# A change to a kernel

A Trainium2 kernel in raw Bass. Each change is traced through the code before it is run; then its result is given, and at the end why.

## The inputs

From the reference program:

~~~python
D_MODEL = 1024
BATCH = 1
SEQ = 256
DEPTH = 1
N_META = 16
NORM_EPS = 1e-6
DA_HEADS = 8
DA_HEAD_DIM = 64
DA_V_DIM = 2 * DA_HEAD_DIM
DA_QK = DA_HEADS * 2 * DA_HEAD_DIM
DA_V = DA_HEADS * DA_V_DIM
Q_BLOCK = 128
ALIBI_SLOPES = tuple(2.0 ** (-8.0 * (h + 1) / DA_HEADS) for h in range(DA_HEADS))
DN_HEADS = 8
DN_HEAD_DIM = 128
DN_QK = DN_HEADS * DN_HEAD_DIM
DN_V = DN_HEADS * DN_HEAD_DIM
DN_CONV = 4
DN_CHUNK = 64
N_GROUPS = 4
EXPERTS_PER_GROUP = 8
N_EXPERTS = N_GROUPS * EXPERTS_PER_GROUP
D_EXPERT = 256
TOP_K = 2
IN_SIZES = (DA_QK, DA_QK, DA_V, DN_QK, DN_QK, DN_V, DN_V, DN_HEADS, DN_HEADS, D_MODEL, D_MODEL)
IN_OFFSETS = tuple(int(s) for s in np.cumsum(IN_SIZES)[:-1])
W_IN_COLS = int(sum(IN_SIZES))
kernel_name = "hybrid_diffattn_gdn_hmoe_block"
F32 = jnp.float32
~~~

The reference program's inputs, by name, type and shape:

~~~text
x: float32 [1, 256, 1024]
meta_tokens: float32 [16, 1024]
norm1_w: float32 [1, 1024]
w_in: float32 [1, 1024, 9232]
lambda_q1: float32 [1, 64]
lambda_k1: float32 [1, 64]
lambda_q2: float32 [1, 64]
lambda_k2: float32 [1, 64]
da_subln_w: float32 [1, 128]
dn_conv_w: float32 [1, 4, 3072]
dn_A_log: float32 [1, 8]
dn_dt_bias: float32 [1, 8]
dn_norm_w: float32 [1, 128]
w_branch_attn: float32 [1, 1024, 1024]
w_branch_dn: float32 [1, 1024, 1024]
w_out: float32 [1, 1024, 1024]
norm2_w: float32 [1, 1024]
router_group_w: float32 [1, 1024, 4]
router_group_b: float32 [1, 4]
router_expert_w: float32 [1, 1024, 32]
router_expert_b: float32 [1, 32]
expert_w_gate: float32 [1, 32, 1024, 256]
expert_w_up: float32 [1, 32, 1024, 256]
expert_w_down: float32 [1, 32, 256, 1024]
final_norm_w: float32 [1024]
~~~

## The kernel

This version passes the check below. Parts that the changes do not touch are left out, as marked.

~~~python
from contextlib import ExitStack
import math
import concourse.bass as bass
from concourse import mybir
# ... lines 5 to 10 stand in the diff
TT = SEQ // P
H = 8
SCALE = 64 ** -0.5
LAMBDA_INIT = 0.8 - 0.6 * math.exp(-0.3 * 0)
EPS = 1e-6
NEG = -1e30
CONV = 4
N_GROUPS, PER_GROUP, N_EXPERTS, D_EXPERT = 4, 8, 32, 256
EPB = 4
N_BATCH = N_EXPERTS // EPB
CAP = P // EPB
UNIT = 2048
SLOTS = 12
NEXTRA = 4
NSS = 3 * H
# ... lines 26 to 30 left out
AX = mybir.AxisListType.X
# ... lines 32 to 36 left out
SPLIT = [n for n, (kind, _) in enumerate(TILES) if kind not in ("ya", "out")]
# ... lines 38 to 43 left out
def hybrid_block(nc, x, meta_tokens, norm1_w, w_in, lambda_q1, lambda_k1, lambda_q2, lambda_k2, da_subln_w,
# ... lines 45 to 47 left out
    with ExitStack() as ctx:
# ... lines 49 to 53 left out
        bank = [ctx.enter_context(nc.psum_tensor(f"bank{i}", [P, 512], F32)) for i in range(8)]
# ... lines 55 to 61 left out
                return ap.rearrange("p (a b c) -> p a b c", b=shape[1], c=shape[2])
            return ap
        def rounded(name, start, a, b, kind=F32R):
            t = nc.alloc_sbuf_tensor_at(name, [P, a * b], kind, offset=base + 4 * start)
            return t[:, :].rearrange("p (a b) -> p a b", b=b)
        def new(*shape):
            start = top[0]
            top[0] += math.prod(shape)
            assert top[0] <= FLOATS, top[0]
            return at(start, *shape)
        ring = new(SLOTS, UNIT)
        w_hi = [rounded(f"w_hi{i}", (TSLOTS + i) * UNIT, NC, P) for i in range(NSPLIT)]
        w_lo = [rounded(f"w_lo{i}", (TSLOTS + i) * UNIT + D, NC, P) for i in range(NSPLIT)]
        spare = (TSLOTS + NSPLIT) * UNIT
# ... lines 76 to 82 stand in the diff
        c_rs, c_mean_eps = new(1), new(1)
        slot_no = new(CAP)
        keep4, keep32 = new(TT, 4), new(TT, 32)
        const = new(4)
        c_eps, c_one = (const[:, i:i + 1] for i in range(2))
        vec = new(P)
        lam_in, lam = new(4, 64), new(8)
        ssq, rstd = new(4), new(4)
        NCOL = 2 * H + 1
        blog, alog, dtb, eA, beta, g, sp, tmp17 = (new(NCOL) for _ in range(8))
        gc2 = new(2, NCOL)
        egc, begc, kdec, egt, ngc, nbeta = (new(NCOL) for _ in range(6))
        ba_meta = new(16)
        mx, rsum, rinv, nmax = (new(2, 2) for _ in range(4))
# ... lines 97 to 103 left out
        dv_tok, dvT_meta, dkT_meta = new(TT, H, P), new(H, META), new(H, META)
# ... lines 105 to 128 left out
        NB = 8
        work = [[new(4, P) for _ in range(NB)] for _ in range(2)]
# ... lines 131 to 182 left out
        dn_pe = [sem("dn_pe_a"), sem("dn_pe_b")]
# ... lines 184 to 212 left out
        def split_source(eng, q):
            n = SPLIT[q]
            u, half = divmod(n, 2)
# ... lines 216 to 218 left out
            return unit(u)[:, :, half * P:(half + 1) * P]
        def split_high(q):
            nc.scalar.activation(w_hi[q % NSPLIT], split_source(nc.scalar, q), ACT.Copy).then_inc(w_hi_ready, 1)
        def split_low(q):
            src = split_source(nc.vector, q)
            nc.vector.wait_ge(w_hi_ready, q + 1)
            nc.vector.tensor_tensor(w_lo[q % NSPLIT], src, w_hi[q % NSPLIT].bitcast(F32), ALU.subtract).then_inc(w_lo_ready, 1)
# ... lines 226 to 230 left out
        def row(v, n):
            return v.rearrange("a n -> (a n)").unsqueeze(0).broadcast_to([P, n])
# ... lines 233 to 238 left out
        TOKENS = [slice(META + t * P, META + (t + 1) * P) for t in range(TT)] + [slice(0, META)]
# ... lines 240 to 254 left out
        def merge_rows(a, width):
            return a.unsqueeze(2).broadcast_to([P, a.shape[1], width])
        TR = []
        for h in range(H):
            TR.append(("v", h))
        for m in range(SLOTS_A):
            if 2 <= m < ATT_UNITS + 2:
                TR.append(("w", m - 2))
            if m >= 16 + 2 and m - 2 < 24:
                TR.append(("dv", m - 2 - 16))
        TR_NO = {k: i for i, k in enumerate(TR)}
        STEPS = ["s0", "s1", "s2", "s3", "s4", "s5", "s6", "s7", "x1", "t1", "x2", "t2", "x3", "t3", "w", "v", "o", "q"]
        META_STEPS = ["s0", "s1", "s2", "s3", "s4", "s5", "s6", "s7", "w", "m"]
        DN = [("meta", 0, s) for s in META_STEPS]
        for t in range(TT):
            for s in STEPS:
                DN += [(t, 0, s), (t, 1, s)]
        WORKS = {
# ... lines 273 to 285 stand in the diff
                return t == 0
            return s in WORKS[engine]
        def done(engine, key, before=False):
            chain = [k for k in DN if k[1] == key[1]]
            upto = chain.index(key) + (0 if before else 1)
            return sum(works(engine, k) for k in chain[:upto])
        def wait_step(eng, engine, key, before=False):
            sems = {"pe": dn_pe, "dve": dn_dve, "act": dn_act, "pool": dn_pool}[engine]
            n = done(engine, key, before)
            if n:
                eng.wait_ge(sems[key[1]], n)
        every, first_half, rest = slice(None), slice(0, H // 2), slice(H // 2, H)
        RESULTS = [[(every, every, slice(0, SEQ - P)), (every, first_half, slice(SEQ - P, SEQ))],
                   [(every, rest, slice(SEQ - P, SEQ))]]
        AFTER = 4
        filler = list(range(FIRST["dq"] + SLOTS_A, FIRST["yd"] - AFTER))
        after = list(range(FIRST["yd"] - AFTER, FIRST["yd"]))
        MIX_ORDER = []
        groups = [[k] for k in DN if k[0] == "meta"]
        pairs = [k for k in DN if k[0] != "meta"]
# ... lines 306 to 333 left out
        def _(sp):
# ... lines 335 to 422 left out
        def _(pool):
            n_step = [0]
            def link(ins):
                n_step[0] += 1
                ins.then_inc(pool_step, 1)
                pool.wait_ge(pool_step, n_step[0])
# ... lines 429 to 431 left out
            link(pool.memset(ones, 1.0))
            select(ident, ones, [[-1, P]], ALU.is_equal, 0.0, 0, 1).then_inc(ident_ready, 1)
            pool.memset(c_eps, EPS)
            pool.memset(one_of, 0.0)
            for keep in (keep4, keep32):
                link(pool.memset(keep, 1.0))
                pool.memset(keep[:, :, 0:1], 0.0)
            pool.memset(c_rs, 0.0)
            pool.memset(c_one, 1.0)
            link(pool.memset(causal_add, 0.0))
            select(tri, ones, [[1, P]], ALU.is_ge, 0.0, 0, -1)
            select(strict, ones, [[1, P]], ALU.is_gt, 0.0, 0, -1)
            link(select(causal_add, causal_add, [[1, P]], ALU.is_ge, NEG, 0, -1))
            def blocks(dst, src, size, fill=0.0):
                v = dst.rearrange("p (b s) -> p b s", s=size)
                w = src.rearrange("p (b s) -> p b s", s=size)
                link(select(v, w, [[-size, P // size], [0, size]], ALU.is_ge, fill, 0, 1))
                link(select(v, v, [[size, P // size], [0, size]], ALU.is_ge, fill, size - 1, -1))
# ... lines 450 to 460 stand in the diff
            pool.iota(slot_no.bitcast(I32), [[1, CAP]], base=0, channel_multiplier=0)
            for t in range(TT):
                pool.iota(dist[:, t, :].bitcast(I32), [[1, L]], base=-(META + t * P), channel_multiplier=-1)
            pool.memset(v_meta, 0.0)
            pool.memset(rs_rows, 0.0)
            for i in range(2):
                pool.memset(wT[:, i, 0, :], 0.0)
            for i in range(2):
                pool.memset(cbuf[:, i, 0:CONV - 1], 0.0)
            pool.memset(one_of[:, P - 1:P], 1.0)
            link(select(c_rs, c_rs, [[0, 1]], ALU.is_ge, -0.5 * math.log(P), -H, 1))
            link(select(c_mean_eps, c_eps, [[0, 1]], ALU.is_ge, EPS * P, 2 * H - 1, -1))
            link(select(c_rs, c_rs, [[0, 1]], ALU.is_ge, 0.5 * math.log(P) + math.log(1.0 - LAMBDA_INIT), 2 * H - 1, -1))
            link(pool.memset(rsum, 0.0))
# ... lines 475 to 480 left out
                h, t = divmod(i, TT)
                b = i % NPREP
                if i == 0:
                    pool.wait_ge(const_ready, 1)
                if i >= NPREP:
                    pool.wait_ge(biased, i - NPREP + 1)
                nk = META + (t + 1) * P
                pool.tensor_scalar(bias[:, b, 0:nk], dist[:, t, 0:nk], 2.0 ** (-(h + 1)) / SCALE, 0.0,
                                   ALU.mult, ALU.add).then_inc(bias_ready, 1)
            for i in range(ATT_UNITS):
                att_prep(i)
            def dn(t, c, s):
                if not works("pool", (t, c, s)):
                    return
# ... lines 495 to 511 stand in the diff
                last.then_inc(dn_pool[c], 1)
            for what, arg in BEHIND:
                if what == "dn":
                    dn(*arg)
            pool.wait_ge(norms_in, 16 * 6)
            pool.wait_ge(lgT_ps, 1)
            for t in range(TT):
                pool.wait_ge(u2_scaled, t + 1)
                pool.tensor_tensor(u2[:, t, :].rearrange("p (c q) -> p q c", c=NC),
                                   u2_scaled_tok[:, t, :].rearrange("p (q c) -> p q c", c=NC),
                                   norm2_b.rearrange("p (q c) -> p q c", c=NC), ALU.mult).then_inc(u2_ready, 1)
            pool.wait_ge(rank_ready, 1)
            pool.tensor_scalar(eq, rank, float(CAP), None, ALU.is_ge).then_inc(routed, 1)
            pool.wait_ge(routed, 1)
            pool.tensor_tensor(ovf, eq, comb, ALU.mult).then_inc(ovf_ready, 1)
        @block.tensor
        def _(pe):
            pe.wait_ge(ident_ready, 1)
            for t in range(3):
                rows = P if t < TT else META
                pe.wait_ge(xn_ready, t + 1)
                for c in range(NC):
                    last = pe.transpose(bank[2 + 2 * t + c // 4][:, (c % 4) * P:(c % 4) * P + rows],
                                        xin[0:rows, t, c * P:(c + 1) * P], ident[0:rows, 0:rows])
                last.then_inc(xT_ready, 1)
                if t == 0:
                    pe.wait_ge(vec_in, 16 * 5)
                    pe.transpose(bank[0][:, 0:N_VEC], vec_rows[0:N_VEC, :], ident[0:N_VEC, 0:N_VEC]).then_inc(vec_T, 1)
            def ba_logit_products():
                pe.wait_ge(wba_in, 16)
                for t in range(3):
                    rows, c0 = (P, META + t * P) if t < TT else (META, 0)
                    for c in range(NC):
                        last = pe.matmul(bank[2][0:rows, 16 * t:16 * t + 16], uT[:, c, c0:c0 + rows], w_ba[:, c, :],
                                         start=(c == 0), stop=(c == NC - 1))
                last.then_inc(ba_ready, 1)
            def tile(n):
                kind, j = TILES[n]
                u, half = divmod(n, 2)
# ... lines 551 to 559 left out
                if kind == "ya":
                    if j == 0:
                        pe.wait_ge(qk_ready, NSS)
                    for c in range(NC):
                        last = pe.matmul(ps[:, 0:SEQ], unit(u)[:, c, half * P:(half + 1) * P], yaT[:, c, :],
# ... lines 565 to 587 left out
            def tr_values(h, key, src, with_meta):
                tr_free(key)
                if with_meta:
                    pe.transpose(bank[4][0:META, 0:P], src[:, 0:META], ident)
                for t in range(TT):
                    last = pe.transpose(bank[4][:, (t + 1) * P:(t + 2) * P], src[:, META + t * P:META + (t + 1) * P], ident)
# ... lines 594 to 609 left out
            for n in range(FIRST["aq"], FIRST["dq"]):
# ... lines 611 to 614 left out
                if n == FIRST["aq"] + 1:
                    pe.wait_ge(g_ready, 1)
                    real, own = slice(0, 2 * H), slice(2 * H, NCOL)
                    pe.matmul(bank[5][:, 0:16], tri, g[:, real], start=True, stop=True)
                    pe.matmul(bank[5][:, 16:17], tri16, g[:, own], start=True, stop=True)
                    pe.matmul(bank[5][:, 17:33], ones, g[:, real], start=True, stop=True)
                    pe.matmul(bank[5][:, 33:34], block16, g[:, own], start=True, stop=True).then_inc(gc_ready, 1)
            def att_scores(i):
# ... lines 623 to 627 left out
                for m in range(2):
                    half = slice(64 * m, 64 * m + 64)
                    last = pe.matmul(bank[2 + m][:, 0:nk], aqT[half, h, t * P:(t + 1) * P], akT[half, h, 0:nk],
                                     start=True, stop=True, tile_position=(64 * m, 0))
                last.then_inc(scores_ready, 1)
            def att_turn(i):
# ... lines 634 to 637 left out
                pe.transpose(bank[4][0:META, 0:P], w[:, 0:META], ident)
                for k in range(t + 1):
                    last = pe.transpose(bank[4][:, (k + 1) * P:(k + 2) * P], w[:, META + k * P:META + (k + 1) * P], ident)
# ... lines 641 to 663 left out
            def spread(k):
# ... lines 665 to 672 left out
                pe.matmul(spread_bank(k)[:, 0:L], ident[:, SPREAD[k]:SPREAD[k] + 1].broadcast_to([P, P]), rs_rows,
# ... lines 674 to 692 left out
            def dn(t, c, s):
                w = work[c]
                X, Y, Z = (bank[2 + 3 * c + i][:, :].rearrange("p (h i) -> p h i", h=4) for i in range(3))
                n = 1 if t == "meta" else 4
# ... lines 697 to 701 left out
                    pe.wait_ge(gate_cols, 2)
                def each(o, lhsT, rhs, start=True, stop=True):
                    for h in range(n):
                        last = pe.matmul(o[:, h, :], lhsT(h), rhs(h), start=start, stop=stop)
                    return last
                if t == "meta":
                    kT = lambda h: dkT_meta.rearrange("p h i -> p (h i)")
                    vT = lambda h: dvT_meta.rearrange("p h i -> p (h i)")
                    col = lambda h: g[:, 2 * H:2 * H + 1]
                    lower = tri16
                else:
                    cols = slice(META + t * P, META + (t + 1) * P)
                    kT = lambda h: dkT[:, 4 * c + h, cols]
                    qT = lambda h: dqT[:, 4 * c + h, cols]
# ... lines 716 to 721 stand in the diff
                elif s == "s1":
                    for h in range(n):
                        last = pe.transpose(X[:, h, :], w[1][:, h, :], ident)
                    if t != "meta":
                        last = each(Z, kT, qT)
                elif s == "s2":
# ... lines 728 to 757 stand in the diff
                    else:
                        last = each(X, buf(2), buf(0))
                elif s == "m":
                    for half in range(2):
                        last = pe.matmul(bank[2 + half][:, :], w[7][:, 0, :], um[:, 4 * half:4 * half + 4, :],
                                         start=True, stop=True)
                elif s == "v":
                    for h in range(n):
                        pe.matmul(Z[:, h, :], w[0][:, h, :], w[4][:, h, :], start=True, stop=False)
                        last = pe.matmul(Z[:, h, :], w[6][:, h, :], S[:, 4 * c + h, :], start=False, stop=True)
                elif s == "o":
                    for h in range(n):
                        pe.matmul(Y[:, h, :], S[:, 4 * c + h, :], qT(h), start=True, stop=False)
                        last = pe.matmul(Y[:, h, :], w[5][:, h, :], w[3][:, h, :], start=False, stop=True)
                    if t < TT - 1:
                        last = each(X, buf(7), buf(5))
                elif s == "q":
                    last = pe.matmul(Z, ones, w[6], start=True, stop=True)
                last.then_inc(dn_pe[c], 1)
            for what, arg in MIX_ORDER:
# ... lines 778 to 781 left out
                else:
                    if arg == (0, 1, "s0"):
                        pe.wait_ge(qk_ready, NSS)
                        wait_step(pe, "dve", ("meta", 0, "m"))
                        wait_step(pe, "act", ("meta", 0, "m"))
# ... lines 787 to 789 left out
            def piece_turn(i):
# ... lines 791 to 793 left out
                for k in range(2):
                    for t in range(TT):
                        last = pe.transpose(bank[4 + i % 2][:, (2 * k + t) * P:(2 * k + t + 1) * P],
                                            h_tok[:, t, (2 * i + k) * P:(2 * i + k + 1) * P], ident)
# ... lines 798 to 805 left out
            def piece_seed(t, i):
                return pe.matmul(bank[2 * t + i // 2][:, (i % 2) * 256:(i % 2 + 1) * 256], ident,
# ... lines 808 to 821 left out
            for t in range(TT):
                last = pe.transpose(bank[6][:, 256 + 64 * t:256 + 64 * t + 36], lgT[0:36, t * P:(t + 1) * P], ident[0:36, 0:36])
# ... lines 824 to 829 left out
            pe.matmul(bank[7][:, 32:64], ones, asg[:, 0, :], start=True, stop=False)
            pe.matmul(bank[7][:, 32:64], strict, asg[:, 1, :], start=False, stop=True).then_inc(ranked, 1)
            pe.wait_ge(routed, 1)
            pe.matmul(bank[5][:, 0:TT * 32], ones, eq.rearrange("p t k -> p (t k)"), start=True, stop=True).then_inc(ov_sum, 1)
            pe.wait_ge(u2_ready, TT)
            def batch(pair, odd):
# ... lines 836 to 850 left out
                for c in range(NC):
                    for e in range(EPB):
                        last = pe.matmul(bank[4][CAP * e:CAP * (e + 1), :], xg[:, c, CAP * e:CAP * (e + 1)],
                                         gate_up(e, odd)[:, c], start=(c == 0), stop=(c == NC - 1),
                                         tile_position=(0, CAP * e))
# ... lines 856 to 858 left out
                for t in range(TT):
                    last = pe.transpose(bank[5][:, t * P:(t + 1) * P], pickw[:, t].rearrange("p e s -> p (e s)"), ident)
                last.then_inc(gathered, 1)
                pe.wait_ge(hid_ready, b + 1)
                for fc in range(2):
                    last = pe.transpose(bank[5][:, (2 + fc) * P:(3 + fc) * P], hid.rearrange("p (q c) -> p c q", c=2)[:, fc], ident)
# ... lines 865 to 868 left out
                for half in range(2):
                    for fc in range(2):
                        for e in range(EPB):
                            last = pe.matmul(bank[6 + half][CAP * e:CAP * (e + 1), :], hidT[:, fc, CAP * e:CAP * (e + 1)],
                                             down_of(e)[:, fc, half * 512:(half + 1) * 512], start=(fc == 0), stop=(fc == 1),
                                             tile_position=(0, CAP * e))
                    last.then_inc(down_used, 1)
                for half in range(2):
                    pe.wait_ge(down_a if half == 0 else down_d, b + 1)
                    for t in range(TT):
                        last = pe.matmul(bank[2 * t + half][:, :], pickT[:, t, :], dsb[:, half * 512:(half + 1) * 512],
# ... lines 880 to 885 left out
            with pe.If(beyond > 0):
                for s in (f_y, f_hT, f_sum):
                    pe.sem_inc(s, 1)
                for t in range(TT):
                    for c in range(NC):
                        last = pe.transpose(bank[4 + 2 * t + c // 4][:, (c % 4) * P:(c % 4 + 1) * P],
                                            u2[:, t, c * P:(c + 1) * P], ident)
                last.then_inc(f_u2T_ps, 1)
                pe.wait_ge(f_u2T, 1)
                with pe.Fori(0, N_EXPERTS) as e:
# ... lines 896 to 904 left out
                    for t in range(TT):
                        for half in range(2):
                            k = 2 * t + half
                            for fc in range(2):
                                last = pe.matmul(bank[5][:, :], fhT[:, fc, t * P:(t + 1) * P], f_down[:, fc, half * 512:(half + 1) * 512],
# ... lines 910 to 912 left out
                            last = pe.matmul(bank[k][:, :], ident, dsb[:, 0:512], start=False, stop=False, skip_group_check=True)
                            last.then_inc(f_sum, 1)
        @block.scalar
        def _(act):
# ... lines 917 to 923 left out
            def link(ins):
                n_step[0] += 1
                ins.then_inc(act_step, 1)
                act.wait_ge(act_step, n_step[0])
            act.wait_ge(x_in, 16 * 3)
            squares = at(zone, 3, D)
            for t in range(4):
                if t < 3:
                    rows = P if t < TT else META
                    act.activation(squares[0:rows, t, :], xin[0:rows, t, :], ACT.Square, accum_out=ssq[0:rows, t:t + 1]).then_inc(ssq_ready, 1)
                if t:
                    rows = P if t - 1 < TT else META
                    act.wait_ge(var_ready, t)
                    link(act.activation(rstd[0:rows, t - 1:t], ssq[0:rows, t - 1:t], ACT.Ln))
                    act.activation(rstd[0:rows, t - 1:t], rstd[0:rows, t - 1:t], ACT.Exp, scale=-0.5).then_inc(rstd_ready, 1)
            def decay_logs():
                act.wait_ge(ba_logits, 1)
                act.wait_ge(const_ready, 1)
                act.activation(beta, blog, ACT.Exp, scale=-1.0)
# ... lines 943 to 950 left out
            def tile_out(n):
# ... lines 952 to 956 left out
                if kind == "ak":
                    if j == 0:
                        act.wait_ge(uT_ready, 3)
                    last = act.activation(akT[:, j, :], ps[:, 0:L], ACT.Copy)
                elif kind == "av":
                    if j >= 2:
                        act.wait_ge(tr_ready, j - 1)
                    last = act.activation(vtmp[:, j % 2, :], ps[:, 0:L], ACT.Copy)
                elif kind == "aq":
                    last = act.activation(aqT[:, j, :], ps[:, 0:SEQ], ACT.Copy)
                elif kind in ("dq", "dk", "dv"):
# ... lines 968 to 970 left out
                    act.activation(cbuf[:, c % 2, CONV - 1:], ps[:, 0:L], ACT.Copy)
# ... lines 972 to 975 left out
                    last = act.activation(acc[:, c % NACC, :], ps[:, 0:L], ACT.Copy, scale=tap(CONV - 1, c))
                else:
# ... lines 978 to 980 left out
                    if kind == "gate":
                        act.activation(gx[:, k % 2, :], ps[:, 0:SEQ], ACT.Copy, scale=0.5)
                    last = act.activation(gs[:, k % 2, :], ps[:, 0:SEQ], ACT.Tanh, scale=0.5)
                last.then_inc(tile_copied, 1)
            def tr_out(key):
# ... lines 986 to 988 left out
                if kind == "v":
                    act.activation(v_meta[0:META, i, :], ps[0:META, 0, :], ACT.Copy)
                    last = act.activation(v_tok[:, :, i, :], ps[:, 1:3, :], ACT.Copy)
                elif kind == "dv":
                    last = act.activation(dv_tok[:, :, i, :], ps[:, 1:3, :], ACT.Copy)
                else:
# ... lines 995 to 997 left out
                    act.activation(wT[0:META, i % 2, 0, :], ps[0:META, 0, :], ACT.Copy)
                    last = act.activation(wT[:, i % 2, 1:2 + t, :], ps[:, 1:2 + t, :], ACT.Copy)
# ... lines 1000 to 1003 left out
            for t in range(3):
                act.wait_ge(uT_ready, t + 1)
                act.activation(uT_hi[:, :, TOKENS[t]], uT[:, :, TOKENS[t]], ACT.Copy).then_inc(u_hi, 1)
# ... lines 1007 to 1049 left out
            for m in range(SLOTS_A):
# ... lines 1051 to 1055 left out
                if 18 <= m < 26:
                    act.wait_ge(silu_ready, m - 2 + 1)
                    act.activation(dvT_meta[:, m - 18, :], acc[:, (m - 2) % NACC, 0:META], ACT.Copy)
                if 2 <= m < ATT_UNITS + 2:
                    tr_out(("w", m - 2))
                if 18 <= m < 26:
                    tr_out(("dv", m - 18))
                for q in splits_at(FIRST["dq"] + m):
                    split_high(q)
                if m < ATT_UNITS:
                    att_exp(m)
                if 4 <= m < ATT_UNITS + 4 and m % 2 == 0:
                    att_sq((m - 4) // 2)
                if m == 20:
                    roots()
            def dn(t, c, s):
                if not works("act", (t, c, s)):
                    return
# ... lines 1074 to 1079 stand in the diff
                if s == "s0":
                    act.wait_ge(dec_masked[c], {"meta": 1, 0: 2 - c, 1: 3 - c}[t])
                    if t != "meta":
                        act.activation(w[7][:, 0:n, :], X[:, 0:n, :], ACT.Exp)
                    for h in range(n):
# ... lines 1085 to 1101 stand in the diff
                    last = act.activation(w[5][:, 0:n, :], Z[:, 0:n, :], ACT.Copy)
                elif s == "m":
                    last = act.activation(S[:, 0:4, :], X, ACT.Copy)
                elif s == "o":
                    last = act.activation(w[6][:, 0:n, :], Y[:, 0:n, :], ACT.Square)
                elif s == "q":
                    link(act.activation(w[7][:, 0:n, :], Z[:, 0:n, :], ACT.Ln, scale=1.0 / P, bias=c_eps))
                    last = act.activation(w[7][:, 0:n, :], w[7][:, 0:n, :], ACT.Exp, scale=-0.5)
                last.then_inc(dn_act[c], 1)
            act.wait_ge(qk_ready, N_DN)
            for what, arg in BEHIND:
                if what == "split":
                    for q in splits_at(arg):
                        split_high(q)
# ... lines 1116 to 1119 left out
                elif what == "result":
                    wait_step(act, "pool", (TT - 1, arg, "q"))
                    for part in RESULTS[arg]:
                        last = act.activation(yd_hi[part], gateT[part], ACT.Copy)
# ... lines 1124 to 1130 left out
            act.dma_start(fnorm_b, final_norm_w.unsqueeze(0).broadcast_to([P, D])).then_inc(norms_in, 16)
# ... lines 1132 to 1151 left out
            for t in range(TT):
                act.activation(u2_scaled_tok[:, t, :], h_tok[:, t, :], ACT.Copy, scale=rstd[:, t:t + 1]).then_inc(u2_scaled, 1)
# ... lines 1154 to 1158 left out
            link(act.activation(junk[:, 0:TT * 32], bank[5][:, 0:TT * 32], ACT.Copy, accum_out=ovcnt[:, 0:1]))
            act.activation(ovi, ovcnt[:, 0:1], ACT.Copy).then_inc(ov_flag, 1)
            with act.Fori(0, N_BATCH) as b:
                act.wait_ge(gathered, b * 3 + 2)
                act.activation(xg[:, 0:4, :], bank[6][:, :].rearrange("p (c i) -> p c i", i=P), ACT.Copy).then_inc(xg_a, 1)
# ... lines 1164 to 1166 left out
                act.activation(dsb[:, 0:512], bank[6][:, :], ACT.Copy).then_inc(down_a, 1)
# ... lines 1168 to 1176 left out
            for t in range(TT):
                if t:
                    act.wait_ge(ssq3_ready, t)
                for half in range(2):
                    last = act.activation(junk[:, half * 512:(half + 1) * 512], bank[2 * t + half][:, :], ACT.Square,
                                          accum_out=sc[:, 8 + half, t:t + 1])
# ... lines 1183 to 1187 left out
        def _(dve):
            n_step = [0]
            def link(ins):
                n_step[0] += 1
                ins.then_inc(dve_step, 1)
                dve.wait_ge(dve_step, n_step[0])
            def mark(ins):
                n_step[0] += 1
                ins.then_inc(dve_step, 1)
            def follow():
                dve.wait_ge(dve_step, n_step[0])
            tt, ts, stt = dve.tensor_tensor, dve.tensor_scalar, dve.scalar_tensor_tensor
            for t in range(4):
                if t < 3:
                    rows = P if t < TT else META
                    dve.wait_ge(ssq_ready, t + 1)
                    ts(ssq[0:rows, t:t + 1], ssq[0:rows, t:t + 1], 1.0 / D, EPS, ALU.mult, ALU.add).then_inc(var_ready, 1)
                if t:
                    rows = P if t - 1 < TT else META
                    dve.wait_ge(rstd_ready, t)
                    ts(xin[0:rows, t - 1, :], xin[0:rows, t - 1, :], rstd[0:rows, t - 1:t], None, ALU.mult).then_inc(xn_ready, 1)
# ... lines 1209 to 1213 left out
            def low_of_tokens(t):
                dve.wait_ge(uT_ready, t + 1)
                dve.wait_ge(u_hi, t + 1)
                tt(uT_lo[:, :, TOKENS[t]], uT[:, :, TOKENS[t]], uT_hi[:, :, TOKENS[t]].bitcast(F32), ALU.subtract).then_inc(u_lo, 1)
            for t in range(3):
                dve.wait_ge(xT_ready, t + 1)
                rows = P if t < TT else META
                for k in range(2):
                    ps = bank[2 + 2 * t + k][:, :].rearrange("p (c i) -> p c i", i=P)[:, :, 0:rows]
                    last = tt(uT[:, 4 * k:4 * k + 4, TOKENS[t]], ps,
                              vec[:, V_NORM1 + 4 * k:V_NORM1 + 4 * k + 4].unsqueeze(2).broadcast_to([P, 4, rows]), ALU.mult)
# ... lines 1225 to 1230 left out
            own = slice(2 * H, NCOL)
# ... lines 1232 to 1254 left out
            def decays():
                dve.wait_ge(g_exp, 1)
                link(ts(beta, beta, 1.0, None, ALU.add))
                link(dve.reciprocal(beta, beta))
                ts(nbeta, beta, -1.0, None, ALU.mult)
                link(stt(sp, alog, 0.0, sp, ALU.max, ALU.add))
                stt(g, sp, -1.0, eA, ALU.mult, ALU.mult).then_inc(g_ready, 1)
            def decay_sums():
# ... lines 1263 to 1266 left out
                tt(kdec, gc2[:, 1, :], gc2[:, 0, :], ALU.subtract).then_inc(gc_copied, 1)
            def decay_products():
                dve.wait_ge(gate_cols, 1)
                tt(begc, beta, egc, ALU.mult).then_inc(gate_cols, 1)
# ... lines 1271 to 1384 left out
                if m >= 22:
                    split_lows(FIRST["dq"] + m)
            def dn(t, c, s):
                if not works("dve", (t, c, s)):
                    return
                w = work[c]
                X, Y, Z = (bank[2 + 3 * c + i][:, :].rearrange("p (h i) -> p h i", h=4)[:, 0:1 if t == "meta" else 4, :] for i in range(3))
                n = 1 if t == "meta" else 4
                k0 = 2 * H if t == "meta" else t * H + 4 * c
                hs = slice(4 * c, 4 * c + 4)
                per_head = lambda v: v[:, k0:k0 + n].unsqueeze(2).broadcast_to([P, n, P])
                if s == "s2":
                    wait_step(dve, "dve", (t, c, "s1"))
                else:
# ... lines 1399 to 1404 stand in the diff
                    wait_step(dve, "act", (t, c, s))
                    link(tt(b(1), Y, b(0), ALU.mult))
                    last = tt(b(1), b(1), each_head(strict), ALU.mult)
                elif s == "s1":
                    last = tt(b(2), X, per_head(nbeta), ALU.mult)
# ... lines 1410 to 1438 stand in the diff
                elif s == "m":
                    last = dve.tensor_copy(S[:, 4:8, :], bank[3][:, :].rearrange("p (h i) -> p h i", h=4))
                elif s == "o":
                    for h in range(n):
                        last = stt(S[:, 4 * c + h, :], S[:, 4 * c + h, :], egt[:, k0 + h:k0 + h + 1], X[:, h, :], ALU.mult, ALU.add)
                elif s == "q":
                    wait_step(dve, "act", (t, c, s))
                    flat = lambda a: a.rearrange("p h i -> p (h i)")
                    last = stt(flat(b(7)), flat(Y), vec[:, V_DNW:V_DNW + 1], flat(b(7)), ALU.mult, ALU.mult)
                last.then_inc(dn_dve[c], 1)
            dve.wait_ge(tr_copied, len(TR))
            for what, arg in BEHIND:
                if what == "split":
                    split_lows(arg)
# ... lines 1453 to 1456 left out
                elif what == "result":
                    wait_step(dve, "pool", (TT - 1, arg, "q"))
                    dve.wait_ge(yd_hi_ready, arg + 1)
                    for part in RESULTS[arg]:
                        last = tt(yd_lo[part], gateT[part], yd_hi[part].bitcast(F32), ALU.subtract)
# ... lines 1462 to 1464 left out
            def piece_out(i):
                dve.wait_ge(hT_ps, i + 1)
                tt(u2T[:, 2 * i:2 * i + 2, :], bank[4 + i % 2][:, :].rearrange("p (c i) -> p c i", c=2),
                   vec[:, V_NORM2 + 2 * i:V_NORM2 + 2 * i + 2].unsqueeze(2).broadcast_to([P, 2, SEQ]), ALU.mult).then_inc(hT_ready, 1)
# ... lines 1469 to 1483 left out
            wide = lambda v, n: v.unsqueeze(2).broadcast_to([P, TT, n])
            sc_ = lambda i: sc[:, i, :]
            for t in range(TT):
                mark(stt(lg[:, t, :], bank[6][:, 256 + 64 * t:256 + 64 * t + 36], rstd[:, t:t + 1], r_b, ALU.mult, ALU.add))
            follow()
            link(dve.tensor_reduce(sc_(0), lg[:, :, 0:4], AX, ALU.max))
            mark(tt(gd, lg[:, :, 0:4], wide(sc_(0), 4), ALU.subtract))
# ... lines 1491 to 1498 left out
            for t in range(TT):
                last = tt(me[:, t, :].rearrange("p (g e) -> p g e", g=4), lg[:, t, 4:36].rearrange("p (g e) -> p g e", g=4),
                          pen[:, t, :].unsqueeze(2).broadcast_to([P, 4, PER_GROUP]), ALU.add)
# ... lines 1502 to 1511 left out
            tt(sc_(4), sc_(2), sc_(1), ALU.subtract).then_inc(r_exp_in, 1)
# ... lines 1513 to 1528 left out
            with dve.Fori(0, N_BATCH) as b:
                dve.wait_ge(gathered, b * 3 + 1)
                for t in range(TT):
                    last = tt(pick[:, t], slot_no.unsqueeze(1).broadcast_to([P, EPB, CAP]),
                              rank[:, t, bass.ds(b * EPB, EPB)].unsqueeze(2).broadcast_to([P, EPB, CAP]), ALU.is_equal)
                last.then_inc(pick_made, 1)
                dve.wait_ge(pick_made, b + 1)
                for t in range(TT):
                    last = tt(pickw[:, t], pick[:, t],
                              comb[:, t, bass.ds(b * EPB, EPB)].unsqueeze(2).broadcast_to([P, EPB, CAP]), ALU.mult)
# ... lines 1539 to 1552 left out
            with dve.If(beyond > 0):
# ... lines 1554 to 1560 left out
                with dve.Fori(0, N_EXPERTS) as e:
# ... lines 1562 to 1566 left out
                    for t in range(TT):
                        for half in range(2):
                            k = 2 * t + half
# ... lines 1570 to 1577 left out
            for t in range(TT):
                dve.wait_ge(rstd3_ready, t + 1)
                for half in range(2):
                    cols = slice(half * 512, (half + 1) * 512)
                    last = stt(result[:, t, cols], bank[2 * t + half][:, :], rstd[:, t:t + 1], fnorm_b[:, cols], ALU.mult, ALU.mult)
# ... lines 1583 to 1606 left out
~~~

## The check

Each version is built for the chip and then run in the instruction-level simulator with its race detector on. The run must end, and the outputs must be finite and agree with the reference within bounds. A version can fail by a data race, a semaphore race, a deadlock, NaN or inf, wrong values, a read of memory that it has not written, or a refusal by the build. The simulator fills memory that was never written with NaN and refuses most reads of bytes that still belong to an earlier tile.

## Change 1, to the kernel above

~~~diff
--- before.py
+++ after.py
@@ -5,6 +5,7 @@
 P = 128
 D = 1024
 NC = D // P
+Q = P // 2
 META = 16
 SEQ = 256
 L = META + SEQ
@@ -76,7 +77,8 @@
         gx, gs = at(spare, 2, SEQ), at(spare + 2 * SEQ, 2, SEQ)
         S = at(spare + 4 * SEQ, H, P)
         ident, ones, tri, strict, causal_add = (new(P) for _ in range(5))
-        block16, off32, off64, off128 = (new(P) for _ in range(4))
+        block16 = new(P)
+        ident_c, block16_c, off32_c, off64_c = (new(Q) for _ in range(4))
         tri16, causal_add16, spread16 = (new(P) for _ in range(3))
         own_head = new(H)
         one_of = new(2 * P - 1)
@@ -273,13 +275,17 @@
             "pe": set(STEPS + META_STEPS),
             "dve": {"s0", "s1", "s2", "s3", "s4", "s5", "s6", "s7", "t1", "t2", "t3", "q", "m"},
             "act": {"s0", "s2", "s3", "s4", "s5", "s7", "x1", "x2", "x3", "w", "v", "o", "q", "m"},
-            "pool": {"s1", "s2", "s7", "t1", "t2", "q"},
+            "pool": {"s1", "s7", "t1", "q"},
         }
+        def small(c, i, half):
+            return work[c][i].rearrange("p h (a e) -> p a (h e)", a=1)[:, 0, half * 4 * Q:(half + 1) * 4 * Q].rearrange("p (h e) -> p h e", e=Q)
+        def diagonal(a, q):
+            return a[q * Q:(q + 1) * Q, :, q * Q:(q + 1) * Q]
         def works(engine, key):
             t, _, s = key
             if t == "meta":
                 if engine == "pool":
-                    return s == "s2"
+                    return False
                 if engine in ("dve", "act") and s == "w":
                     return engine == "dve"
             if engine == "dve" and s == "o":
@@ -450,11 +456,16 @@
             blocks(block16, ones, META)
             blocks(tri16, tri, META)
             blocks(causal_add16, causal_add, META, NEG)
-            blocks(off32, ones, 32)
-            blocks(off64, ones, 64)
-            link(pool.tensor_tensor(off128, ones, off64, ALU.subtract))
-            link(pool.tensor_tensor(off64, off64, off32, ALU.subtract))
-            link(pool.tensor_tensor(off32, off32, block16, ALU.subtract))
+            for q in range(2):
+                rows, cols = slice(q * Q, (q + 1) * Q), slice(q * Q, (q + 1) * Q)
+                pool.tensor_copy(ident_c[rows, :], ident[rows, cols])
+                link(pool.tensor_copy(block16_c[rows, :], block16[rows, cols]))
+                link(pool.memset(off32_c[rows, :], 0.0))
+                for b in range(2):
+                    half = slice(q * Q + 32 * b, q * Q + 32 * b + 32)
+                    link(pool.memset(off32_c[half, 32 * b:32 * b + 32], 1.0))
+                link(pool.tensor_scalar(off64_c[rows, :], off32_c[rows, :], -1.0, 1.0, ALU.mult, ALU.add))
+                link(pool.tensor_tensor(off32_c[rows, :], off32_c[rows, :], block16_c[rows, :], ALU.subtract))
             link(pool.tensor_copy(own_head, block16.rearrange("p (b s) -> p b s", s=META)[:, :, 0]))
             pool.tensor_copy(spread16[0:META, :].rearrange("p (b s) -> p b s", s=META),
                              ident[0:META, 0:META].unsqueeze(1).broadcast_to([META, H, META]))
@@ -495,17 +506,14 @@
                 w = work[c]
                 n = 1 if t == "meta" else 4
                 hs = slice(4 * c, 4 * c + 4)
-                every = lambda m: m.unsqueeze(1).broadcast_to([P, n, P])
                 for engine in ("pe", "act", "dve"):
                     wait_step(pool, engine, (t, c, s))
                 if s == "s1":
                     q = dqT[:, hs, META + t * P:META + (t + 1) * P]
                     last = pool.tensor_tensor(q, q, w[7][:, 0:n, :], ALU.mult)
-                elif s == "s2":
-                    last = pool.tensor_tensor(w[5][:, 0:n, :], w[1][:, 0:n, :], every(block16), ALU.mult)
-                elif s in ("s7", "t1", "t2"):
-                    off = {"s7": off32, "t1": off64, "t2": off128}[s]
-                    last = pool.tensor_tensor(w[4][:, 0:n, :], w[1][:, 0:n, :], every(off), ALU.mult)
+                elif s in ("s7", "t1"):
+                    mask = {"s7": off32_c, "t1": off64_c}[s]
+                    last = pool.tensor_tensor(small(c, 4, 0), small(c, 1, 0), mask.unsqueeze(1).broadcast_to([P, n, Q]), ALU.mult)
                 elif s == "q":
                     y = gateT[:, hs, t * P:(t + 1) * P]
                     last = pool.tensor_tensor(y, y, w[7][:, 0:n, :], ALU.mult)
@@ -716,6 +724,15 @@
                     col = lambda h: g[:, t * H + 4 * c + h:t * H + 4 * c + h + 1]
                     lower = tri
                 buf = lambda i: (lambda h: w[i][:, h, :])
+                Xs, Ys, Zs = (bank[2 + 3 * c + i][:, 0:4 * Q].rearrange("p (h i) -> p h i", h=4) for i in range(3))
+                def both(o, lhsT, rhs, quarters=(0, 1)):
+                    for h in range(n):
+                        for q in quarters:
+                            rows = slice(q * Q, (q + 1) * Q)
+                            last = pe.matmul(o[rows, h, :], lhsT[rows, h, :], rhs[rows, h, :], start=True, stop=True,
+                                             tile_position=(q * Q, q * Q))
+                    return last
+                T, TT_, X_ = small(c, 6, 0), small(c, 5, 1), small(c, 5, 0)
                 if s == "s0":
                     each(X, lambda h: col(h).broadcast_to([P, P]), lambda h: lower)
                     last = each(Y, kT, kT)
@@ -728,30 +745,34 @@
                     for h in range(n):
                         last = pe.transpose(Y[:, h, :], w[2][:, h, :], ident)
                 elif s == "s3":
-                    each(X, buf(4), buf(5))
-                    last = each(Z, buf(5), buf(4))
+                    both(Xs, small(c, 4, 0), small(c, 4, 1))
+                    last = both(Zs, small(c, 4, 1), small(c, 4, 0))
                 elif s == "s4":
-                    each(Y, buf(0), buf(6))
-                    each(X, buf(2), buf(0))
-                    last = each(Z, buf(0), buf(2))
+                    both(Ys, small(c, 5, 0), T)
+                    both(Xs, small(c, 5, 1), small(c, 5, 0))
+                    last = both(Zs, small(c, 5, 0), small(c, 5, 1))
                 elif s == "s5":
-                    each(Y, buf(4), buf(6))
-                    last = each(X, buf(5), buf(4))
+                    both(Ys, small(c, 4, 0), T)
+                    last = both(Xs, small(c, 4, 1), small(c, 4, 0))
                 elif s == "s6":
-                    last = each(Z, buf(2), buf(6))
+                    last = both(Zs, small(c, 5, 0), T)
                 elif s == "s7":
-                    for h in range(n):
-                        pe.transpose(X[:, h, :], w[6][:, h, :], ident)
+                    both(Xs, T, ident_c.unsqueeze(1).broadcast_to([P, 4, Q]))
                     for h in range(n):
                         last = pe.transpose(Y[:, h, :], kT(h), ident)
                     if t == "meta":
                         last = pe.transpose(Z[:, 0, :], vT(0), ident)
-                elif s in ("x1", "x2", "x3"):
-                    last = each(Z, buf(4), buf(6))
-                elif s in ("t1", "t2", "t3"):
-                    last = each(X, buf(5), buf(0))
-                    if s != "t3":
-                        last = each(Z, buf(0), buf(5))
+                elif s in ("x1", "x2"):
+                    last = both(Zs, small(c, 4, 0), T)
+                elif s in ("t1", "t2"):
+                    both(Xs, X_, TT_)
+                    last = both(Zs, TT_, X_, (0, 1) if s == "t1" else (0,))
+                elif s == "x3":
+                    for h in range(n):
+                        last = pe.matmul(Zs[Q:P, h, :], small(c, 1, 1)[0:Q, h, :], T[0:Q, h, :], start=True, stop=True, tile_position=(0, Q))
+                elif s == "t3":
+                    for h in range(n):
+                        last = pe.matmul(Xs[0:Q, h, :], X_[Q:P, h, :], w[0][Q:P, h, Q:P], start=True, stop=True, tile_position=(Q, 0))
                 elif s == "w":
                     if t == "meta":
                         last = pe.matmul(Z[:, 0, :], w[0][:, 0, :], w[3][:, 0, :], start=True, stop=True)
@@ -1074,6 +1095,7 @@
                 w = work[c]
                 X, Y, Z = (bank[2 + 3 * c + i][:, :].rearrange("p (h i) -> p h i", h=4) for i in range(3))
                 n = 1 if t == "meta" else 4
+                Xs, Zs = (bank[2 + 3 * c + i][:, 0:4 * Q].rearrange("p (h i) -> p h i", h=4) for i in (0, 2))
                 if s == "q" and c == 0:
                     act.preload_act_table_set("natural_log_exp_and_others")
                 wait_step(act, "pe", (t, c, s))
@@ -1085,17 +1107,20 @@
                         k = 2 * H if t == "meta" else t * H + 4 * c + h
                         last = act.activation(w[0][:, h, :], w[0][:, h, :], ACT.Exp, bias=ngc[:, k:k + 1])
                 elif s == "s2":
-                    last = act.activation(w[1][:, 0:n, :], Y[:, 0:n, :], ACT.Copy)
-                elif s == "s3":
-                    last = act.activation(w[0][:, 0:n, :], X[:, 0:n, :], ACT.Copy)
-                elif s == "s4":
-                    last = act.activation(w[4][:, 0:n, :], X[:, 0:n, :], ACT.Copy)
-                elif s == "s5":
-                    last = act.activation(w[2][:, 0:n, :], X[:, 0:n, :], ACT.Copy)
+                    for q in range(2):
+                        last = act.activation(small(c, 1, 0)[q * Q:(q + 1) * Q, 0:n, :], diagonal(Y, q)[:, 0:n, :], ACT.Copy)
+                    if t != "meta":
+                        last = act.activation(small(c, 1, 1)[0:Q, 0:n, :], Y[0:Q, 0:n, Q:P], ACT.Copy)
+                elif s in ("s3", "s4", "s5"):
+                    last = act.activation(small(c, 4 if s == "s4" else 5, 0)[:, 0:n, :], Xs[:, 0:n, :], ACT.Copy)
+                elif s == "s7" and t == "meta":
+                    for q in range(2):
+                        last = act.activation(diagonal(w[0], q)[:, 0:n, :], Xs[q * Q:(q + 1) * Q, 0:n, :], ACT.Copy)
                 elif s == "s7":
-                    last = act.activation(w[0][:, 0:n, :], X[:, 0:n, :], ACT.Copy)
+                    last = act.activation(small(c, 5, 1)[:, 0:n, :], Xs[:, 0:n, :], ACT.Copy)
                 elif s in ("x1", "x2", "x3"):
-                    last = act.activation(w[5][:, 0:n, :], Z[:, 0:n, :], ACT.Copy)
+                    rows = slice(Q if s == "x3" else 0, P)
+                    last = act.activation(small(c, 5, 0)[rows, 0:n, :], Zs[rows, 0:n, :], ACT.Copy)
                 elif s == "w" and t != "meta":
                     last = act.activation(w[6][:, 0:n, :], X[:, 0:n, :], ACT.Copy, scale=-1.0)
                 elif s == "v":
@@ -1399,6 +1424,8 @@
                     wait_step(dve, "pe", (t, c, s))
                 b = lambda i: w[i][:, 0:n, :]
                 each_head = lambda m: m.unsqueeze(1).broadcast_to([P, n, P])
+                Xs, Ys, Zs = (bank[2 + 3 * c + i][:, 0:4 * Q].rearrange("p (h i) -> p h i", h=4)[:, 0:n, :] for i in range(3))
+                T = small(c, 6, 0)[:, 0:n, :]
                 if s == "s0":
                     mask = causal_add16 if t == "meta" else causal_add
                     tt(b(0), X, mask.unsqueeze(1).broadcast_to([P, n, P]), ALU.add).then_inc(dec_masked[c], 1)
@@ -1410,29 +1437,43 @@
                     if t != "meta":
                         last = tt(b(3), Z, b(0), ALU.mult)
                 elif s == "s2":
-                    link(tt(b(4), b(2), each_head(block16), ALU.mult))
-                    last = tt(b(6), b(4), each_head(ident), ALU.add)
+                    a16 = small(c, 4, 0)[:, 0:n, :]
+                    for q in range(2):
+                        mark(tt(a16[q * Q:(q + 1) * Q], diagonal(b(2), q),
+                                block16_c[q * Q:(q + 1) * Q, :].unsqueeze(1).broadcast_to([Q, n, Q]), ALU.mult))
+                    follow()
+                    tt(T, a16, ident_c.unsqueeze(1).broadcast_to([P, n, Q]), ALU.add)
+                    wait_step(dve, "pe", (t, c, s))
+                    for q in range(2):
+                        rows = slice(q * Q, (q + 1) * Q)
+                        last = tt(small(c, 4, 1)[rows, 0:n, :], diagonal(Y, q), block16_c[rows, :].unsqueeze(1).broadcast_to([Q, n, Q]), ALU.mult)
                 elif s == "s3":
-                    last = dve.tensor_copy(b(2), Z)
+                    last = dve.tensor_copy(small(c, 5, 1)[:, 0:n, :], Zs)
                 elif s == "s4":
-                    dve.tensor_copy(b(5), Z)
-                    last = tt(b(6), Y, b(6), ALU.add)
+                    dve.tensor_copy(small(c, 4, 1)[:, 0:n, :], Zs)
+                    last = tt(T, Ys, T, ALU.add)
                 elif s == "s5":
-                    last = tt(b(6), Y, b(6), ALU.add)
+                    last = tt(T, Ys, T, ALU.add)
                 elif s == "s6":
-                    last = tt(b(6), Z, b(6), ALU.add)
+                    last = tt(T, Zs, T, ALU.add)
                 elif s == "s7":
                     last = tt(b(7), Y, per_head(kdec), ALU.mult)
                     if t == "meta":
                         last = tt(b(3), Z, per_head(beta), ALU.mult)
                     else:
                         last = tt(b(2), Y, per_head(begc), ALU.mult)
-                elif s in ("t1", "t2", "t3"):
-                    last = tt(b(0), X, b(0), ALU.add)
-                    if s != "t3":
-                        last = tt(b(6), Z, b(6), ALU.add)
-                    else:
-                        last = tt(b(4), dv_tok[:, t, hs, :], per_head(beta), ALU.mult)
+                elif s == "t1":
+                    turned = small(c, 5, 1)[:, 0:n, :]
+                    tt(turned, Xs, turned, ALU.add)
+                    last = tt(T, Zs, T, ALU.add)
+                elif s == "t2":
+                    tt(T[0:Q], Zs[0:Q], T[0:Q], ALU.add)
+                    for q in range(2):
+                        rows = slice(q * Q, (q + 1) * Q)
+                        last = tt(diagonal(b(0), q), Xs[rows], small(c, 5, 1)[rows, 0:n, :], ALU.add)
+                elif s == "t3":
+                    dve.tensor_copy(b(0)[0:Q, :, Q:P], Xs[0:Q])
+                    last = tt(b(4), dv_tok[:, t, hs, :], per_head(beta), ALU.mult)
                 elif s == "w":
                     last = tt(um, Z[:, 0, :].unsqueeze(1).broadcast_to([P, H, P]),
                               own_head.unsqueeze(2).broadcast_to([P, H, P]), ALU.mult)
~~~

### Trace

1. Hunks in order.
   - `Q = 64` is added.
   - Constants: `off32, off64, off128` leave. `ident_c, block16_c, off32_c, off64_c`, each [P,64], come in. The floats go from 512 to 384, so space shrinks.
   - `WORKS["pool"]` loses s2 and t2, and meta has no pool step. `small(c,i,half)` is a [P,4,64] half of `work[c][i]`. `diagonal` picks the 64x64 diagonal blocks.
   - Pool constants: compact masks are built per 64 rows.
   - Pool `dn`: s7 and t1 multiply `small(c,1,0)` into `small(c,4,0)`.
   - PE `dn`: `both` issues 64x64 matmuls at `tile_position=(q*Q, q*Q)` into 256 columns of X, Y, Z. x3 and t3 are cross blocks.
   - ACT `dn`: s2, s3-s5, s7, x1-x3 write the compact halves.
   - DVE `dn`: s2 to s6 and t1 to t3 are compact. s2 now also reads bank Y.

2. Is `small` the right memory? "p h (a e) -> p a (h e)" with a=1 merges 4x128 into 512 contiguous floats. Half 0 is 0:256 and half 1 is 256:512, each split with e=64. The halves are disjoint, so ACT writing `small(c,5,0)` and DVE writing `small(c,5,1)` in s3 do not overlap. The same holds for buffer 4 in s4.

3. Are the constants right and written in order? For q=1, b=1, `half` is 96:128 and the columns are 32:64, so the ones form the second 32-block of the lower quarter. The start partitions are 0, 32, 64 and 96. `off64_c = 1 - off32_c` is taken while `off32_c` still holds the full 32-blocks. Then `off32_c -= block16_c`. Each of these is linked, as is the zero memset. The `ident_c` copy is followed by linked work. `block16` still exists for `own_head`. The consumers come after the gates, whose chain in `decay_logs` contains `act.wait_ge(const_ready, 1)`; the line that raises it is left out.

4. Does the algebra hold? Let N be `b(2)`, strictly lower.
   - s2: `a16` is N16, T is I+N16, and `small(c,4,1)` is N16 transposed.
   - s3: X is (N²)^T into half (5,0), and Z is N² into (5,1).
   - s4: Y is N²T, X is (N⁴)^T into (4,0), and Z is N⁴ into (4,1).
   - s5: Y is N⁴T, and X is (N⁸)^T into (5,0).
   - s6: Z is N⁸T.
   - s7: T against `ident_c` gives T^T into (5,1).
   - x1/t1 join 16-blocks with `off32_c`, and x2/t2 join 32-blocks with `off64_c`.

   t2 updates only `T[0:Q]`, and x3 reads only `T[0:Q, h, :]`. The diagonals of `b(0)` receive T^T of both quarters.

5. Does the 128 join hold? `small(c,1,1)[0:Q]` is `Y[0:Q, 0:n, Q:P]`, the upper-right of N^T. x3 gives N21·T11 on rows 64-127 at tile (0,64). ACT copies rows Q:P into `small(c,5,0)`. t3 multiplies `X_[Q:P]` by `w[0][Q:P, h, Q:P]` at (64,0), giving (T22·N21·T11)^T on rows 0-63. DVE puts it in `b(0)[0:Q,:,Q:P]`. Only rows that were written are read in each case.

6. Is the lower-left of `b(0)` zero, now that no full copy overwrites w[0]? s0 adds `causal_add`, which is NEG where the column is below the partition, and ACT then takes Exp, which gives 0 there. For meta, `causal_add16` is NEG outside the 16-blocks, so both off-diagonal quarters are 0 and s7 fills the diagonals. It closes.

7. Do reuse and counts hold? `works` drives both increments and `done`, so removing pool s2/t2 lowers both sides together. Pool s7 waits for PE s7, after PE's s5 read of `small(c,4,0)`. Pool t1 waits for PE t1, after x1. In t3 DVE overwrites `b(4)` after PE t3, which follows x2. The PE-side waits for the other engines are in lines left out. In DVE s2 two `mark`s and `follow` order `a16` before T. No cycle shows.

8. Are operands legal? DVE's quarter operations take inputs at partition 0 or 64 together, so no two SBUF inputs differ in quadrant. The new Pool operands are all SBUF. The PE tiles match their operand start partitions.

9. Does `both` collide with itself? The two matmuls write rows 0-63 and 64-127 of one bank from row tiles 0 and 64. The Trainium skill (PSUM) quotes the vendor that different row tiles may not access one bank at once, but its measured error is for one bank × quadrant. Here the quadrants are disjoint and the issuer is one engine. This remains a lesser risk.

10. Who reads Y at s2? PE writes it with `pe.transpose(Y[:, h, :], w[2][:, h, :], ident)`, in bank 3 for c=0 and bank 6 for c=1.
    - ACT: `wait_step(act, "pe", (t, c, s))`, then `act.activation(small(c, 1, 0)..., diagonal(Y, q)[:, 0:n, :], ACT.Copy)` for q=0,1, and for a token chunk also `Y[0:Q, 0:n, Q:P]`.
    - DVE: `wait_step(dve, "pe", (t, c, s))`, then `tt(small(c, 4, 1)..., diagonal(Y, q), ...)`.

    Both are released by the same PE count. Does anything put one after the other? ACT s2 waits on PE alone. DVE s2 waits on its own s1, on `follow`, and on PE. Neither waits on the other's s2.

11. Can they overlap in time? DVE first does three SBUF operations of up to 256 columns, which run beside PE's four transposes. ACT runs three copies of up to 256 columns once PE ends. DVE's first read of Y can fall within ACT's copies, and both cover quadrants 0-1 and then 2-3 of one bank. The Trainium skill (PSUM) says ScalarE-read with VectorE-read on one bank × quadrant at once raises `PSUM_COLLISION`, with wrong data for the readers, even at disjoint columns.

12. Does a neighbouring step show this pairing as intended? In s3 ACT reads X and DVE Z. In s4 and s5 ACT reads X and DVE reads Y or Z. In s7 ACT reads X and DVE Y. In m they read banks 2 and 3. In s0 both read X, but ACT first waits for `dec_masked[c]`, which DVE raises after its read. Only the new s2 has two engines on one bank without a wait. Before the change, DVE s2 read no PSUM, and Pool took the masked transpose from SBUF. So this suspicion stays open, and it is first met at ("meta", 0, "s2").

13. Weighing: the algebra, masks, reuse, operand legality and counts all close. The strongest finding is the unordered ACT and DVE access to bank Y at s2, present in every s2 of the schedule. The row-tile sharing in `both` is weaker and comes one step later. Two reads do not change data, so a detector that ignores read pairs would let the version through. The forecast is a PSUM bank conflict at s2.

Verdict before the run: it fails with a data race (chance of passing: 42 in 100).

### Result

The version failed with a data race.

~~~text
PsumBankConflict: PSUM bank conflict (core 0): Activation READ(bank3) and the earlier DVE READ(bank3) both use PSUM bank 3, partitions 0-31, and nothing orders them: the earlier instruction is DVE instruction #385 and engine Activation is only synchronized with DVE instructions through #378.
Prior Instruction I-6733 : DVE TensorTensor wait:S[dn_pe_a]>=3 out=[dt.float32@arena_49_set+42424:[[53100, 64], [1, 64]]] in=[dt.float32@bank3_set:[[512, 64], [1, 64]], dt.float32@arena_49_set+25408:[[53100, 64], [1, 64]]] op=AluOpType.mult 
Current Instruction I-5517 : ACT Activation wait:S[dn_pe_a]>=3 out=[dt.float32@arena_49_set+40632:[[53100, 64], [1, 64]]] in=[dt.float32@bank3_set:[[512, 64], [1, 64]], 0, 1, 0] func=ActivationFunctionType.Copy 
~~~

## Trying a fix

Steps 10 to 12 found it: both instructions wait for the same `dn_pe_a` >= 3 and read `bank3`, which is `Y` for c=0 in the meta s2. ACT is synchronized only through DVE #378, short of the read #385. DVE's read needs ACT's s2 count.

~~~diff
--- before.py
+++ after.py
@@ -1445,4 +1445,5 @@
                     tt(T, a16, ident_c.unsqueeze(1).broadcast_to([P, n, Q]), ALU.add)
                     wait_step(dve, "pe", (t, c, s))
+                    wait_step(dve, "act", (t, c, s))
                     for q in range(2):
                         rows = slice(q * Q, (q + 1) * Q)
~~~

ACT raises `dn_act[c]` after its last copy from `Y`, so DVE's two reads follow all of ACT's. ACT has an s2 in every chunk, and no printed line makes it wait for DVE's s2, so neither a count nor a cycle breaks. DVE s0 and q already use such a wait. Left over are the row tiles of `both` sharing a bank and any numerical slip that the first fault hid. Chance of passing: 80 in 100.

The patched version passed the check.

The pass confirms that ordering the two readers of `Y` removes the conflict and that the added wait closes no cycle. The patched version was not run on a chip. The patch cures the fault and gives up the overlap of the two reads. "DVE's read needs ACT's s2 count" is too narrow: ACT's s2 could instead wait for DVE's. The PE wait kept above is implied by the new one.

## Why change 1 failed

The deciding rule stands in the message and on the Trainium skill's PSUM page: two engines on one bank and quadrant need an order, even when both only read.

Before the change DVE's s2 read only SBUF, and Pool masked ACT's copy in `w[1]`, so ACT alone read the bank.

A run on a chip would go wrong if the reads overlap: the page measures `PSUM_COLLISION` and wrong data for this pairing. That was not run here.

The trace in hindsight. The forecast was right. Steps 10 and 11 decided it. Step 11's four transposes and three copies are those of a token chunk; the meta s2 that the message names has one transpose and two copies. Step 12's comparison with the other steps stands when recounted, and its place of first meeting, ("meta", 0, "s2"), matches the wait for 3.

Step 13's hypothetical of a detector that ignores read pairs is answered by the message, which reports two READs.

Step 3 rested on the unprinted raise of `const_ready`, and step 7 left PE's waits to unprinted lines. The patched version leaves `both` as it was, so its pass settles step 9's doubt about row tiles for the checker only; on a chip it was not run.

To carry over. When a change makes a second engine read or write a PSUM bank in a quadrant that another engine also uses, check that a chain of waits orders the two accesses, even when both only read, because a shared wait on the producer does not order them.
